# A change to a kernel

A Trainium2 kernel in raw Bass. Each change is traced through the code before it is run; then its result is given, and at the end why.

## The inputs

From the reference program:

~~~python
D_MODEL = 1024
BATCH = 1
SEQ = 1024
DEPTH = 1
GLA_HEADS = 4
GLA_DV = D_MODEL // GLA_HEADS
GLA_DK = GLA_DV // 2
GLA_RANK = 16
GLA_TAU = 16.0
GLA_CHUNK = 64
SWA_HD = 64
SWA_HEADS = D_MODEL // SWA_HD
SWA_KV_HEADS = 2
SWA_WINDOW = 128
ROPE_DIM = SWA_HD // 4
ROPE_THETA = 500000.0
D_FF = 2816
CONV_W = 3
N_BRANCH = 2
LN_EPS = 1e-5
RMS_EPS = 1e-6
ALPHA = (2.0 * DEPTH) ** 0.25
BETA = (8.0 * DEPTH) ** -0.25
N_MOD = 6
SPLITS = (
    GLA_HEADS * GLA_DK,
    GLA_HEADS * GLA_DK,
    GLA_HEADS * GLA_DV,
    GLA_HEADS * GLA_DV,
    GLA_RANK,
    SWA_HEADS * SWA_HD,
    SWA_KV_HEADS * SWA_HD,
    SWA_KV_HEADS * SWA_HD,
    N_BRANCH * D_MODEL,
)
D_IN = sum(SPLITS)
SPLIT_POINTS = tuple(int(v) for v in np.cumsum(SPLITS)[:-1])
_first_inputs = first_inputs
_narrow_inputs = first_inputs
DEPTH_2 = 2
GRID_W = 64
CTX_LEN = 256
N_EVEN = (DEPTH_2 + 1) // 2
N_ODD = DEPTH_2 // 2
NORM_EPS = 1e-6
ROPE_BASE = 10000.0
RET_HEADS = 8
RET_HD = 64
RWKV_HEADS = 8
def setup_inputs(seed=0):
    out = dict(first_inputs(seed))
    for name, value in second_inputs(seed + 1).items():
        if name != "x":
            out[name + "_2"] = value
    return out
def setup_inputs(seed=0):
    import zlib
    import numpy as np
    out = dict(_drawn_inputs(seed))
    spreads = {}
    factors = {}
    for name, (base, spread) in spreads.items():
        noise = np.random.default_rng([zlib.crc32(name.encode()), seed]).standard_normal(out[name].shape)
        drawn = base * np.exp(spread * noise) if base else spread * noise
        out[name] = __import__('jax').numpy.asarray(drawn.astype(out[name].dtype))
    for name, factor in factors.items():
        out[name] = (out[name] * factor).astype(out[name].dtype)
    return out
~~~

## The kernel

This version passes the check below. Parts that the changes do not touch are left out, as marked.

~~~python
import math
from collections import namedtuple
from contextlib import ExitStack, contextmanager
import numpy as np
import concourse.bass as bass
from concourse import mybir
F32 = mybir.dt.float32
I32 = mybir.dt.int32
U32 = mybir.dt.uint32
F32R = mybir.dt.float32r
ALU = mybir.AluOpType
ACT = mybir.ActivationFunctionType
# ... lines 13 to 16 left out
SEQ = 1024
NT = SEQ // P
# ... lines 19 to 25 left out
DMA = 16
# ... lines 27 to 32 left out
def stage(nc, name, *signals):
    sems = {s: nc.alloc_semaphore(f"{name}_{s}") for s in signals}
    reset_spent(nc)
    with ExitStack() as mem:
        def sb(label, shape, dt=F32):
            return mem.enter_context(nc.sbuf_tensor(f"{name}_{label}", shape, dt))
        def ps(label, shape=(P, 512), dt=F32):
            return mem.enter_context(nc.psum_tensor(f"{name}_{label}", list(shape), dt))
        with nc.Block(no_gpsimd_drain=True) as block:
            yield block, namedtuple("Signals", signals)(**sems), sb, ps
    SPENT.extend(sems.values())
# ... lines 44 to 54 left out
def gemm_units(s, sb, ps, hi, lo, w, strips, plan, slots=12, pad=0):
# ... lines 56 to 60 left out
    acc = [ps(f"g_acc{i}") for i in range(2)]
# ... lines 62 to 65 left out
    first = [min(u for u in range(units) if plan[u].strip == st) for st in range(len(strips))] + [units]
# ... lines 67 to 147 left out
def late_tiles(s, sb, ident, late, cols, hi, lo, pt, steps, affine=None, rows_in=None, norm="rms"):
# ... lines 149 to 254 left out
GH, GDK, GDV, CH = 4, 128, 256, 64
# ... lines 256 to 258 left out
def project_stage(nc, name, ident, parts, w, tiles, kinds, hi=None, lo=None, gates=None, alpha=1.0, affine=None, norm="rms", final=None, late=None):
    n = len(tiles)
    whole = n - 1 if late else n
# ... lines 262 to 266 left out
    with stage(nc, name, "const", "cols", "w0", "w1", "w2", "w3", "w_hi", "w_lo", "x_even", "x_odd", "z_even", "z_odd", "silu", "gated", "turned", "y_hi", "y_lo", "mm", "r_out", "res_even", "res_odd", "var", "std", "normed", "root", "xn", "back", "h", "h_hi", "h_lo", "kept_even", "kept_odd") as (block, s, sb, ps):
# ... lines 268 to 287 left out
        acc = [[ps(f"acc{i}{j}") for j in range(2)] for i in range(2)]
        pb = [ps(f"pb{i}") for i in range(2)]
# ... lines 290 to 447 left out
        def _(dve):
# ... lines 449 to 478 left out
            def step(what, t):
# ... lines 480 to 534 left out
                if what == "lo" and hi is not None:
                    dve.wait_ge(s.h_hi, t + 1)
                    dve.tensor_tensor(lo[:, :, rows(tiles[t].row)], h[:], hi[:, :, rows(tiles[t].row)], ALU.subtract).then_inc(s.h_lo, 1)
# ... lines 538 to 546 left out
def gla_stage(nc, ident, P1, w_lr, b_lr, norm_g, t_prefix, t_suffix, t_causal, YB, Y1):
# ... lines 548 to 555 left out
    with stage(nc, "gla", "const", "init", "lr_in", "w_in", "x0", "x1", "x2", "ga_even", "ga_odd", "gb_even", "gb_odd", "lrT", "lrT_c", "z",
# ... lines 557 to 582 left out
        S = sb("S", [P, 3, GH, GDV])
        sq = sb("sq", [P, GDV])
# ... lines 585 to 594 left out
            def part(what, t):
                if what != "load":
                    return
                if t >= 3:
                    sp.wait_ge(s.kv, 2 * (t - 3) + 2)
                    sp.wait_ge(s.gated, t - 2)
                sp.dma_start(x_all[:, t % 3], P1[t * P:(t + 1) * P, 0:C_LR]).then_inc((s.x0, s.x1, s.x2)[t % 3], DMA)
# ... lines 602 to 613 left out
        def _(pool):
# ... lines 615 to 621 left out
            def part(what, t):
                par = t % 2
                if what == "out":
                    pool.wait_ge(s.added, t + 1)
                    pool.dma_start(Y1[t * P:(t + 1) * P, :], y[:, par].rearrange("p h v -> p (h v)")).then_inc((s.stored_even, s.stored_odd)[par], DMA)
                    if t + 2 < NT:
                        load(t + 2)
# ... lines 629 to 631 left out
            pool.wait_ge(s.stored_even, NT // 2 * DMA)
            pool.wait_ge(s.stored_odd, NT // 2 * DMA)
# ... lines 634 to 704 left out
        def _(act):
            def part(what, t):
# ... lines 707 to 731 left out
                if what == "square":
# ... lines 733 to 738 left out
                    act.sem_inc(s.sq, 1)
# ... lines 740 to 750 left out
            halves = [za[:, n * NT // 2:(n + 1) * NT // 2] for n in range(2)]
# ... lines 752 to 758 left out
        def _(dve):
            scale = float(GDK) ** -0.5
            def part(what, t):
                x, par = x_all[:, t % 3], t % 2
                if what == "dmid":
# ... lines 764 to 767 left out
                    dve.tensor_tensor(dmid[:], cum, mid[:].broadcast_to([P, 2 * GH, CH]), ALU.subtract).then_inc(s.dmid, 1)
# ... lines 769 to 807 left out
                if what == "var":
                    dve.wait_ge(s.sq, t + 1)
                    dve.tensor_scalar(ss[:], ss[:], 1.0 / GDV, 1e-6, ALU.mult, ALU.add).then_inc(s.var, 1)
                if what == "y":
# ... lines 812 to 814 left out
                    if t >= 2:
                        dve.wait_ge((s.stored_even, s.stored_odd)[par], t // 2 * DMA)
# ... lines 817 to 830 left out
            for t in range(NT):
                dve.wait_ge(s.ln, 2 * t // NT + 1)
                dve.scalar_tensor_tensor(g[:, t], bank[t][:], 0.0, za[:, t], ALU.min, ALU.subtract).then_inc(s.g, 1)
            in_order(part)
SH, SHD, SKV = 16, 64, 2
NEG = -1.0e30
ROPE_F = 8
TWO_PI = 2.0 * math.pi
PI_1 = 6.28125
PI_2 = float(np.float32(TWO_PI - PI_1))
PI_3 = float(np.float32(TWO_PI - PI_1 - float(np.float32(TWO_PI - PI_1))))
ROUND = 12582912.0
PI_LIM = 3.1415925
def swa_tables():
    q, k = np.arange(P)[:, None], np.arange(P)[None, :]
    prev = np.where(k > q, 0.0, NEG)
    cur = np.where(k <= q, 0.0, NEG)
    mask = np.concatenate([prev, cur], 1).astype(np.float32)
# ... lines 849 to 854 stand in the diff
    dve.tensor_scalar(turns, turns, ROUND, None, ALU.add)
    dve.drain()
    dve.tensor_scalar(turns, turns, ROUND, None, ALU.subtract)
    dve.drain()
    dve.scalar_tensor_tensor(out, turns, -PI_1, ang, ALU.mult, ALU.add)
    dve.drain()
    dve.scalar_tensor_tensor(out, turns, -PI_2, out, ALU.mult, ALU.add)
    dve.drain()
    dve.scalar_tensor_tensor(out, turns, -PI_3, out, ALU.mult, ALU.add)
    dve.drain()
    if quarter:
        dve.tensor_scalar(out, out, quarter * TWO_PI, None, ALU.add)
        dve.drain()
    dve.tensor_scalar(out, out, PI_LIM, -PI_LIM, ALU.min, ALU.max)
    dve.drain()
# ... lines 870 to 881 left out
def in_stage(nc, ident, t_eye, padded, src, w_first, b_first, w_in, P1, pos, sinks, t_mask, t_first, t_freq, YB, conds, mods):
    with stage(nc, "g_in", "id_in", "zero", "pad_out", "c_in", "c_silu", "f0", "f1", "f2", "f3", "f4", "f5", "f6", "f7", "bias_T", "row_mm", "rows", "cond", "silu", "rows_in", "cols_T", "cols", "in0", "in1", "in2", "var", "std", "xn", "in_T", "h", "h_hi", "h_lo",
               "m_even", "m_odd", "mb0", "mb1", "mb2", "mb3", "m_acc", "m_mm", "m_res", "m_out_even", "m_out_odd", "const", "init", "arg", "table", "x_even", "x_odd", "roped", "turned", "qkT", "scores", "s_free",
               "neg_max", "probs", "p_turned", "p_copied", "pv", "y", "stored", *G_SIGNALS) as (block, s, sb, ps):
        G = 4
        with nc.sbuf_tensor("g_in_first", [P, KC, 2 * D], F32) as first_w:
# ... lines 888 to 896 left out
        ang = sb("ang", [P, NT, ROPE_F])
        turns = sb("turns", [P, NT, ROPE_F])
        arg = sb("arg", [P, 2, NT, 1, ROPE_F])
# ... lines 900 to 931 left out
        po = ps("po", [P, 2 * G, SHD])
# ... lines 933 to 1039 left out
        def _(pe):
# ... lines 1041 to 1095 left out
            def turn(t):
# ... lines 1097 to 1132 left out
        def _(act):
# ... lines 1134 to 1190 left out
            def unit(u):
# ... lines 1192 to 1194 left out
                if u == SWA_FROM - 2:
                    act.wait_ge(s.arg, 1)
                    act.activation(cs[:], arg[:], ACT.Sin).then_inc(s.table, 1)
# ... lines 1198 to 1356 left out
def ffn_up_stage(nc, ident, hi, lo, left, cols, X1, cv, w_up, conv_w, conv_b, fT):
    with stage(nc, "up", "taps_in", "taps_T", "taps", "w_in", "hi_done", "lo_done", "mm", "act_c", "conv", "gelu", "ps_free", "w_a", "w_b", "w_c", "w_d", "first_hi", "first_lo", *LATE_SIGNALS) as (block, s, sb, ps):
# ... lines 1359 to 1363 left out
        acc = [[ps(f"acc{i}{j}", [P, SEQ]) for j in range(2)] for i in range(2)]
# ... lines 1365 to 1394 left out
        def _(pe):
# ... lines 1396 to 1402 left out
            def whole(par):
# ... lines 1404 to 1499 left out
def down_stage(nc, ident, fT, raw, cols, w, x_in, ctx, X2, gate, affine, kinds, hi, lo):
    blocks = len(PASSES) * FC
    after = blocks + 2
# ... lines 1503 to 1528 left out
    with stage(nc, "down", "const", "cols", "raw_even", "raw_odd", "f_hi", "w_hi", "f_lo", "w_lo", "mm", "evac", "x_even", "x_odd", "var", "std",
# ... lines 1530 to 1541 left out
        acc = [[ps(f"acc{i}{j}") for j in range(2)] for i in range(3)]
# ... lines 1543 to 1654 left out
        def _(dve):
# ... lines 1656 to 1698 left out
            def piece(what, n):
                line, xt = lines[n], x(n)
                first = line.acc is not None
# ... lines 1702 to 1733 left out
                if what == "low":
                    rw = rows(line.pos)
                    dve.wait_ge(s.h_hi, n + 1)
                    dve.tensor_tensor(lo[:, :, rw], h, hi[:, :, rw], ALU.subtract).then_inc(s.h_lo, 1)
# ... lines 1738 to 1746 left out
def even_stage(nc, ident, hi, lo, rest, cols, X2, affine, w_in, U2, U2q, mu, w0, w2, a0, a2, kk_w, ka, rk_w, PC, PD):
# ... lines 1748 to 1750 left out
    with stage(nc, "g_even", "mu_in", "rows", "q_done", "q_out0", "q_out1", "q_out2", "q_out3", "rows_in", "const", "late_const", "x_even", "x_odd", "near", "mixed", "keyed", "root", "tanh", "turned", "tT",
# ... lines 1752 to 1754 left out
        with ExitStack() as early:
            first = lambda label, shape: early.enter_context(nc.sbuf_tensor(f"g_even_{label}", shape, F32))
# ... lines 1757 to 1780 left out
        sq = ring[0][:].rearrange("p (h d) -> p h d", d=HD)
# ... lines 1782 to 1826 left out
            def part(what, t):
                if what == "fetch" and t == 0:
                    load_near(0)
                    load_x(0)
                if what == "fetch_x" and t == 0:
                    shift_stored(sp, 1)
                    load_x(1)
                if what == "rv":
                    tile = slice(t * P, (t + 1) * P)
                    sp.wait_ge(s.mixed, t + 1)
                    sp.dma_start(PC[tile, 0:512], x[:, t % 2, 0:512]).then_inc(rv_out[t % 2], DMA)
                    sp.dma_start(PC[tile, 512:1024], x[:, t % 2, 1024:1536]).then_inc(rv_out[t % 2], DMA)
                    if t + 1 < NTA:
                        load_near(t + 1)
                if what == "result" and t + 2 < NTA:
                    load_x(t + 2)
# ... lines 1843 to 1869 left out
            def part(what, t):
                tile = slice(t * P, (t + 1) * P)
                if what == "okk_out":
                    pool.wait_ge(s.okk, t + 1)
                    pool.dma_start(PC[tile, 1024:1536], okk[:]).then_inc(s.okk_kept, DMA)
                if what == "result":
                    pool.wait_ge(s.scaled_out, t + 1)
                    pool.wait_ge(s.od_done, t + 1)
                    pool.dma_start(PD[:, tile, :].rearrange("d p n -> p d n"), od[:].rearrange("p d a n -> p d (a n)")).then_inc(s.od_kept, DMA)
                if what == "sums":
                    pool.wait_ge(s.k_done, t + 1)
                    pool.dma_start(PC[tile, 1536:], dots[:]).then_inc(s.dots_kept, DMA)
# ... lines 1882 to 1896 left out
            def part(what, t):
                if what == "turn":
                    pe.wait_ge(s.tanh, t + 1)
                    if t:
                        pe.wait_ge(s.freed, 4 * t)
                    for n in range(2):
                        op = pe.transpose(pT[:, n, :], td[:, n, :], ident[:])
                    op.then_inc(s.turned, 1)
                if what == "lora":
                    if t == 0:
                        pe.wait_ge(s.const, 8 * DMA)
                    pe.wait_ge(s.tT, t + 1)
                    pe.wait_ge(s.root, t + 1)
                    for n, d in ((0, 0), (0, 1), (1, 0), (1, 1)):
                        half = slice(d * 64, (d + 1) * 64)
                        pe.matmul(ring[2 * n + d][:], tT[half, n, :], lw[half, n, :], start=True, stop=True).then_inc(s.ring, 1)
# ... lines 1913 to 2044 left out
def retention_tables():
# ... lines 2046 to 2048 left out
    ang = np.concatenate([(t // 64).astype(np.float32)[:, None] * inv, (t % 64).astype(np.float32)[:, None] * inv], -1).astype(np.float32)
# ... lines 2050 to 2058 left out
def retention_stage(nc, ident, U2, decay, t_rope, t_dist, t_qpos, t_kpos, YB2, t_feats, w1, b1, f1, w2h, b2, f2, HID):
    FIRST = (("turn", 1), ("copy", 1), ("kd", 1), ("kv", 1), ("keep", 1), ("rotate", 2), ("dist", 0), ("am", 0), ("score", 1), ("silu", 1), ("forward", 0), ("load", 5))
    SECOND = (("backward", 2), ("place", 2), ("qd", 2), ("out", 1), ("square", 0), ("var", 0), ("root", 0), ("y", 0), ("store", 0))
    def in_order(part):
        for t in range(-1, NTA):
# ... lines 2064 to 2067 left out
                elif 0 <= t + later < NTA and (what != "rotate" or t + later >= NTC):
                    part(what, t + later)
            if t == -1:
# ... lines 2071 to 2087 stand in the diff
        am = sb("am", [P, NTA, 2, 4, P])
        qT = sb("qT", [P, NTA, 4, P])
        kT = sb("kT", [P, 2, 4, P])
# ... lines 2091 to 2093 left out
        qd = sb("qd", [P, 2, 2, 4, P])
# ... lines 2095 to 2109 left out
        sq = sb("sq", [P, HN, HD])
        ss = sb("ss", [P, HN])
        rs = sb("rs", [P, HN, 1])
        y = sb("y", [P, 2, HN, HD])
        feats = sb("feats", [33, SEQ])
# ... lines 2115 to 2123 stand in the diff
        pa = [ps(f"pa{i}", [P, 4, P]) for i in range(2)]
        po = [ps(f"po{i}", [P, 4, P]) for i in range(2)] + [pk]
        qk_in = (s.qk0, s.qk1, s.qk2, s.qk3)
        v_in = (s.v0, s.v1, s.v2, s.v3, s.v4)
        @block.sync
        def _(sp):
            def part(what, t):
                if what == "load":
                    if t >= 4:
                        sp.wait_ge(s.turned, t - 3)
                        sp.wait_ge(s.k_dec, t - 3)
                    sp.dma_start(qk[:, t % 4], U2[t * P:(t + 1) * P, 0:1024]).then_inc(qk_in[t % 4], DMA)
                if what == "out" and t == 0:
                    sp.wait_ge(s.sine, 8)
                    sp.dma_start(HID, hid).then_inc(s.hid_kept, DMA)
                if what == "store":
                    u = BWD_ORDER[t]
                    sp.wait_ge(s.y, t + 1)
                    sp.dma_start(YB2[u * P:(u + 1) * P, 0:512], y[:, t % 2].rearrange("p h d -> p (h d)")).then_inc((s.stored_even, s.stored_odd)[t % 2], DMA)
# ... lines 2143 to 2154 left out
            sp.wait_ge(s.stored_even, NTA // 2 * DMA)
            sp.wait_ge(s.stored_odd, NTA // 2 * DMA)
            sp.wait_ge(s.hid_kept, DMA)
        @block.gpsimd
        def _(pool):
# ... lines 2160 to 2164 left out
            def part(what, t):
                if what == "forward" and t == 0:
                    pool.wait_ge(s.qk, 2)
                    pool.dma_start(z[:], U2[:, U_RZ:U_WZ].rearrange("(t p) n -> p t n", p=P)).then_inc(s.z_in, DMA)
                if what == "forward" and t:
                    pool.wait_ge(s.kv_out, t + 1)
# ... lines 2171 to 2176 stand in the diff
                        pool.wait_ge(s.y_done, t - 1)
                    for a in range(2):
                        e = slice(a * HD, (a + 1) * HD)
                        if u:
                            pool.tensor_copy(st[e, par, 0, :, e], kv[e, u - 1, 0])
                        if t:
                            pool.tensor_copy(st[e, par, 1, :, e], kv[e, BWD_ORDER[t - 1], 1])
                    pool.drain()
                    pool.sem_inc(s.state, 1)
            pool.dma_start(feats[:], t_feats).then_inc(s.f_const, DMA)
            pool.dma_start(w1s[:], w1).then_inc(s.f_const, DMA)
            pool.dma_start(w2s[:], w2h).then_inc(s.f_const, DMA)
            for n, v in enumerate((b1, f1, b2, f2)):
                pool.dma_start(f_cols[:, n:n + 1], v.rearrange("(p a) -> p a", a=1), allow_slow_non_contiguous=True).then_inc(s.f_const, DMA)
# ... lines 2191 to 2196 left out
        def _(pe):
            def part(what, t):
                if what == "turn":
# ... lines 2200 to 2204 left out
                    for half, dst in ((0, pq), (512, pk)):
# ... lines 2206 to 2217 left out
                if what == "score":
                    pe.wait_ge(s.qk, t + 1)
                    if t:
                        pe.wait_ge(s.am, t)
                    for h in range(HN):
# ... lines 2223 to 2237 stand in the diff
                    pe.wait_ge(s.state, t + 1)
                    if t == 0:
                        pe.wait_ge(s.am, NTA)
# ... lines 2241 to 2243 left out
                    for b in range(4):
                        for d in sides:
                            pe.matmul(po[t % 3][:, b, :], qd[:, par, d, b, :], st[:, par, d, b, :], start=d == sides[0], stop=False)
                        for a in range(2):
                            op = pe.matmul(po[t % 3][:, b, a * HD:(a + 1) * HD], am[:, u, a, b, :], v[:, u, (2 * b + a) * HD:(2 * b + a + 1) * HD], start=False, stop=a == 1)
# ... lines 2249 to 2251 left out
        def _(act):
            def part(what, t):
                if what == "copy":
# ... lines 2255 to 2258 left out
                    act.activation(kT[:, t % 2], pk[:], ACT.Copy).then_inc(s.qk, 1)
                if what == "keep":
                    act.wait_ge(s.kv, t + 1)
                    for d in range(2):
                        for a in range(2):
                            e = slice(a * HD, (a + 1) * HD)
# ... lines 2265 to 2274 left out
                if what == "q_exp":
                    for d in range(2):
                        for b in range(4):
# ... lines 2278 to 2287 stand in the diff
                        op = act.activation(z[:, 2 * n:2 * n + 2], z[:, 2 * n:2 * n + 2], ACT.Silu)
                    op.then_inc(s.silu, 1)
                if what == "square":
                    act.wait_ge(s.y_done, t + 1)
                    if t:
                        act.wait_ge(s.y, t)
                    for h in range(HN):
                        act.activation(sq[:, h], po[t % 3][:, h // 2, h % 2 * HD:(h % 2 + 1) * HD], ACT.Square, accum_out=ss[:, h:h + 1])
                    act.drain()
                    act.sem_inc(s.sq, 1)
                if what == "root":
                    act.wait_ge(s.var, t + 1)
                    act.activation(rs[:, :, 0], ss[:], ACT.Sqrt).then_inc(s.std, 1)
            act.wait_ge(s.const, 2 * DMA)
            for a in range(2):
                e = slice(a * HD, (a + 1) * HD)
# ... lines 2304 to 2311 left out
        def _(dve):
            def part(what, t):
                if what == "rotate":
# ... lines 2315 to 2320 left out
                    for n, (u, w) in enumerate(((a, cos), (b, sin), (a, sin), (b, cos))):
                        dve.tensor_tensor(tmp[:, n], u, w, ALU.mult)
                    dve.drain()
                    dve.tensor_tensor(a, tmp[:, 0], tmp[:, 1], ALU.subtract)
# ... lines 2325 to 2327 left out
                if what == "kd":
                    dve.wait_ge(qk_in[t % 4], (t // 4 + 1) * DMA)
                    if t >= 2:
                        dve.wait_ge(s.kv, t - 1)
                    keys = qk[:, t % 4, 512:1024].rearrange("p (h d) -> p h d", d=HD)
# ... lines 2333 to 2350 stand in the diff
                        m = dist[:, 2 * d + 1:2 * d + 2, :].broadcast_to([P, HN, P])
                        dve.scalar_tensor_tensor(dtmp[:, d], dtmp[:, d], HD ** -0.5, m, ALU.mult, ALU.mult)
                    dve.drain()
# ... lines 2354 to 2361 left out
                if what == "qd":
# ... lines 2363 to 2368 left out
                    for d in range(2):
                        op = dve.tensor_tensor(qd[:, par, d], qT[:, u], qdec[:, d], ALU.mult)
                    op.then_inc(s.q_dec, 1)
                if what == "var":
                    dve.wait_ge(s.sq, t + 1)
                    dve.tensor_scalar(ss[:], ss[:], 1.0 / HD, 1e-6, ALU.mult, ALU.add).then_inc(s.var, 1)
                if what == "y":
                    u, par = BWD_ORDER[t], t % 2
                    dve.wait_ge(s.std, t + 1)
                    dve.reciprocal(rs[:], rs[:])
# ... lines 2379 to 2384 stand in the diff
                    dve.drain()
                    dve.tensor_tensor(y[:, par], y[:, par], z[:, u].rearrange("p (h d) -> p h d", d=HD), ALU.mult).then_inc(s.y, 1)
                    dve.drain()
# ... lines 2388 to 2399 left out
def hyena_filter_stage(nc, HID, t_decay, w3, t_fwd, KS):
    BLOCKS = 4
    K2 = NT // 2
    def order():
        yield "table", (0, 0)
        yield "pair", 0
        yield "split", (0, 0)
# ... lines 2407 to 2435 stand in the diff
        so = sb("so", [P, 2, 2, HYW])
        with nc.sbuf_tensor("hy_w3s", [P, 2 * SEQ], F32) as w3s:
            pass
        zt = sb("zt", [P, 4, HYW])
        w3p = sb("w3p", [P, 2 * SEQ])
        rows_ = sb("rows", [P, NT, P], F32R)
        m_hi = sb("m_hi", [P, 2 * SEQ], F32R)
        m_lo = sb("m_lo", [64, 2 * SEQ], F32R)
        dec = sb("dec", [P, K2, 2, HYW])
        zh = sb("zh", [P, 2, NT, HYW], F32R)
        zl = sb("zl", [P, 2, NT, HYW], F32R)
        w = sb("w", [P, 2, NT, P])
        th = sb("th", [P, 2, FCH, NT, P], F32R)
        tl = sb("tl", [P, 2, FCH, NT, P], F32R)
# ... lines 2450 to 2452 left out
        acc = [[ps(f"acc{n}{r}") for r in range(2)] for n in range(2)]
        halves = (slice(0, 64), slice(64, P))
# ... lines 2455 to 2457 left out
        def _(sp):
            def load_w(i):
                n, c = divmod(i, FCH)
                if i >= 2:
# ... lines 2462 to 2470 stand in the diff
            load_w(1)
            sp.dma_start(dec[:, 1:], by_row[:, 1:]).then_inc(s.dec_in, DMA)
            for i in range(2, 2 * FCH):
                load_w(i)
# ... lines 2475 to 2481 stand in the diff
                    pool.tensor_tensor(zl[:, b % 2, k], zsrc, zh[:, b % 2, k], ALU.subtract).then_inc(s.z_lo, 1)
                if what == "out":
                    b, c = at
                    n = b % 2
                    pool.wait_ge(s.s_out, FCH * b + c + 1)
                    pool.dma_start(KS[b // 2, c * P:(c + 1) * P, n * 2 * HYW:(n + 1) * 2 * HYW], so[:, c % 2].rearrange("p a c -> p (a c)")).then_inc((s.ks_even, s.ks_odd)[c % 2], DMA)
            in_order(part)
            for n in range(2):
                pool.wait_ge((s.ks_even, s.ks_odd)[n], BLOCKS * FCH // 2 * DMA)
        @block.tensor
        def _(pe):
            def rows_of(b, k):
                i, r, k2 = call(b, k), k // K2, k % K2
                cols = slice(b * HYW, (b + 1) * HYW)
                if i >= 4:
                    pe.wait_ge(s.scaled, i - 3)
                pe.matmul(fil[i % 4][:], rows_[:, 2 * k2 + r, :], m_hi[:, cols], start=True, stop=False)
                pe.matmul(fil[i % 4][:], rows_[halves[0], 2 * k2 + r, :], m_lo[:, cols], start=False, stop=True).then_inc(s.w3_mm, 1)
            def part(what, at):
                if what == "pair":
                    if at == 0:
                        pe.wait_ge(s.hid_lo, 1)
                        pe.wait_ge(s.w3_lo, 1)
                    for n in range(2):
                        rows_of(2 * at + n, 0)
                if what == "chunk":
                    rows_of(*at)
# ... lines 2509 to 2515 stand in the diff
                    for r in range(2):
                        for k2 in range(K2):
                            k = r * K2 + k2
                            pe.matmul(acc[u % 2][r][:], th[:, n, c, k, :], zh[:, b % 2, k], start=k2 == 0, stop=False)
                            pe.matmul(acc[u % 2][r][:], th[:, n, c, k, :], zl[:, b % 2, k], start=False, stop=False)
                            op = pe.matmul(acc[u % 2][r][:], tl[:, n, c, k, :], zh[:, b % 2, k], start=False, stop=k2 == K2 - 1)
                    op.then_inc(s.s_mm, 1)
            in_order(part)
        @block.scalar
        def _(act):
            def part(what, at):
                if what == "table":
                    n, c = at
                    i = FCH * n + c
                    act.wait_ge((s.w_even, s.w_odd)[i % 2], (i // 2 + 1) * DMA)
                    act.activation(th[:, n, c], w[:, i % 2], ACT.Copy).then_inc(s.t_hi, 1)
                if what == "split":
                    b, k = at
                    if k == 0:
                        act.wait_ge(s.first, b // 2 + 1)
                    else:
                        act.wait_ge(s.scaled, call(b, k) + 1)
                    if b >= 2:
                        act.wait_ge(s.s_mm, FCH * (b - 1))
                    zsrc = zt[:, b % 2] if k == 0 else zt[:, 2 + (7 * b + k - 1) % 2]
                    act.activation(zh[:, b % 2, k], zsrc, ACT.Copy).then_inc(s.z_hi, 1)
                if what == "out":
                    u = FCH * at[0] + at[1]
                    act.wait_ge(s.s_mm, u + 1)
                    if u >= 2:
                        act.wait_ge(s.s_out, u - 1)
                    act.activation(odd[:, u % 2], acc[u % 2][1][:], ACT.Copy).then_inc(s.odd_out, 1)
            act.wait_ge(s.hid_in, 2 * DMA)
            act.activation(flat_tile(hid_hi, halves[1]), by_tile(hid, halves[1]), ACT.Copy).then_inc(s.hid_hi, 1)
            act.activation(flat_tile(rows_, halves[0]), by_tile(hid, halves[0]), ACT.Copy).then_inc(s.hid_hi, 1)
            act.wait_ge(s.paired, 1)
            act.activation(m_hi[:], w3p[:], ACT.Copy).then_inc(s.w3_hi, 1)
            in_order(part)
        @block.vector
        def _(dve):
            def scale(b, k, to):
                r, k2 = k // K2, k % K2
                if k2 == 0 and r == 0 and b == 0:
                    dve.wait_ge(s.dec_first, DMA)
                if k == 1 and b == 0:
                    dve.wait_ge(s.dec_in, DMA)
                dve.wait_ge(s.w3_mm, call(b, k) + 1)
                dve.tensor_tensor(zt[:, to], fil[call(b, k) % 4][:], dec[:, k2, r], ALU.mult).then_inc(s.scaled, 1)
# ... lines 2564 to 2570 stand in the diff
                    dve.tensor_tensor(mean[:], zt[0:1, 0], zt[0:1, 1], ALU.add)
                    dve.drain()
                    for n in range(2):
                        dve.tensor_scalar(zt[0:1, n], mean[:], 0.5, None, ALU.mult)
                    dve.drain()
                    dve.sem_inc(s.first, 1)
                if what == "chunk":
                    b, k = at
# ... lines 2579 to 2586 stand in the diff
                    dve.wait_ge(s.t_hi, i + 1)
                    dve.tensor_tensor(tl[:, n, c], w[:, i % 2], th[:, n, c], ALU.subtract).then_inc(s.t_lo, 1)
                if what == "out":
                    u = FCH * at[0] + at[1]
                    dve.wait_ge(s.odd_out, u + 1)
                    if u >= 2:
                        dve.wait_ge((s.ks_even, s.ks_odd)[u % 2], u // 2 * DMA)
                    if u == 0:
                        dve.wait_ge(s.hid_lo, 1)
                    dve.tensor_tensor(so[:, u % 2, 0], acc[u % 2][0][:], odd[:, u % 2], ALU.add)
                    dve.tensor_tensor(so[:, u % 2, 1], acc[u % 2][0][:], odd[:, u % 2], ALU.subtract)
                    dve.drain()
                    dve.sem_inc(s.s_out, 1)
            dve.wait_ge(s.w3_in, 2 * DMA)
            for o in range(2):
                ahead, back = (w3s[:, (2 * o + n) * HYW:(2 * o + n + 1) * HYW] for n in range(2))
# ... lines 2603 to 2605 left out
            dve.sem_inc(s.paired, 1)
            dve.wait_ge(s.hid_hi, 2)
            dve.tensor_tensor(flat_tile(rows_, halves[1]), by_tile(hid, halves[1]), flat_tile(hid_hi, halves[1]), ALU.subtract).then_inc(s.hid_lo, 1)
            dve.wait_ge(s.w3_hi, 1)
            dve.tensor_tensor(m_lo[:], w3p[halves[0]], m_hi[halves[0]], ALU.subtract).then_inc(s.w3_lo, 1)
# ... lines 2611 to 2623 left out
        before = (j < t) if d == 0 else (j > t)
# ... lines 2625 to 2637 left out
def rwkv_stage(nc, ident, PC, PD, t_sums, t_ends, t_pairs, t_level, t_eye16, AD, TD, RW, U2, ln_w, ln_b, YB2):
# ... lines 2639 to 2642 left out
    halves = [slice(0, HD), slice(HD, P)]
# ... lines 2644 to 2670 left out
        for at in range(-3, UNITS):
# ... lines 2672 to 2679 left out
        for what, n in FINAL:
# ... lines 2681 to 2690 left out
    with stage(nc, "rwkv", "summing", "const", "init", "in_f", "in_b", "v_f", "v_b", "gsum", "before", "exps", "gain", "ew", "turned0", "turned1", "turned_out", "cleared", "amat", "a_out", "mc",
# ... lines 2692 to 2717 left out
        T = sb("T", [P, HN, HD])
# ... lines 2719 to 2833 left out
            def part(what, n, i, d):
                if what == "gain" and n >= 2:
                    pool.wait_ge(s.exps, 2 * n + 2)
                    wait(pool, s.mc, n - 3)
                    pool.tensor_tensor(gain[:, n % 4], ecol[:, (n - 2) % 4, :, 0], ecol[:, n % 4, :, 1], ALU.mult)
                    pool.drain()
                    pool.sem_inc(s.gain, 1)
                if what == "out_out":
                    pool.wait_ge(s.o_out, n + 1)
                    pool.dma_start(RW[d, tokens(i, d), :], O[:]).then_inc((s.stored_f, s.stored_b)[d], DMA)
                if what == "y_bonus":
                    pool.wait_ge(s.y_const, 2 * DMA)
                    if n >= K8:
                        pool.wait_ge(own_z[n], 3 * DMA)
                    else:
                        pool.wait_ge(s.y_in_z, (n + 1) * (3 * DMA))
                    pool.tensor_tensor(v_in(n), v_in(n), ydots[:, d].broadcast_to([P, HN, HD]), ALU.mult)
                    pool.drain()
                    vf = v_in(n).rearrange("p h d -> p (h d)")
                    pool.tensor_tensor(vf, vf, yw[:, 1], ALU.add)
                    pool.drain()
                    pool.sem_inc(s.y_bonus, 1)
                if what == "y_end":
                    pool.wait_ge(s.y_done, n + 1)
                    pool.dma_start(YB2[i * P:(i + 1) * P, 512:1024], yx[:, d]).then_inc((s.y_stored_even, s.y_stored_odd)[d], DMA)
# ... lines 2859 to 2864 left out
        def _(pe):
            pe.wait_ge(s.summing, 2 * DMA)
            def part(what, n, i, d):
# ... lines 2868 to 2878 left out
                if what in ("turn0", "turn1"):
                    first, turned = (0, s.turned0) if what == "turn0" else (2, s.turned1)
# ... lines 2881 to 3167 left out
HYW = 512
NFREQ = SEQ
HALF = NFREQ // 2
FCH = HALF // P
GRID_C, GRID_R = 64, 16
WIN_R, WIN_C = 8, 16
def hyena_tables():
# ... lines 3175 to 3177 left out
    ang = (np.float32(2.0 * math.pi / SEQ) * np.arange(SEQ, dtype=np.float32)[:, None] * bands[None]).astype(np.float32)
    feats = np.concatenate([t, np.cos(ang), -np.sin(ang)], -1).astype(np.float32).T.copy()
# ... lines 3180 to 3188 left out
    before, behind = np.ones((P, NT), np.float32), np.ones((P, NT), np.float32)
    before[0, 0] = 0.0
# ... lines 3191 to 3195 left out
def odd_stage(nc, ident, hi, lo, left, cols, H1, w_in, U3, U3p, KV3, cw, cb, t_edges, VX, rpb, t_hot, BIAS):
# ... lines 3197 to 3200 left out
    with stage(nc, "g_odd", "const", "x_in", "own", "sides", "y_done", "stored", "tab_in", "init", "tab_T", "tab", "hot_even", "hot_odd", "b_mm", "b_out", "b_stored",
# ... lines 3202 to 3217 left out
        pb = ps("pb")
# ... lines 3219 to 3374 left out
def hyena_na_stage(nc, ident, t_fwdb, t_inv, VX, KS, hy_bias, ZO, U3, KV3, BIAS, NA):
# ... lines 3376 to 3400 left out
    with stage(nc, "mix", "z_in", "z_hi", "z_lo", "w_0", "w_1", "w_2", "w_3", "conv_mm", "t_hi", "t_lo", "odd_out", "read", "ks_even", "ks_odd", "ks_read", "prod", "mixed", "b_row", "zb", "g_even", "g_odd",
               "y_done", "z_even", "z_odd", "kq_in", "kq_T", "kq", "v_in", "b_in", "s_mm", "neg_max", "probs", "p_turned", "p_out", "pv", "y", "stored") as (block, s, sb, ps):
        zh = sb("zh", [P, 2, NT // 2, HYW], F32R)
        zl = sb("zl", [P, 2, NT // 2, HYW], F32R)
# ... lines 3405 to 3411 left out
        first = sb("first", [P, 2, 2, 2, HYW])
# ... lines 3413 to 3432 left out
        acc = [ps(f"acc{i}") for i in range(3)]
# ... lines 3434 to 3577 left out
        def _(pe):
# ... lines 3579 to 3620 left out
            def convolve(c):
                b = block_at(c)
                if b.f is not None:
# ... lines 3624 to 3636 left out
                    t_hi, t_lo = (v[:, c % 2].rearrange("p (k q) -> p k q", q=P) for v in (th, tl))
# ... lines 3638 to 3677 left out
        def _(act):
            def scaled(dst, src, j):
# ... lines 3680 to 3855 left out
def tables():
    prefix, suffix, causal = gla_tables()
    mask, first, freq = swa_tables()
    rope, dist, q_pos, k_pos = retention_tables()
    sums, ends, pairs, level, eye16 = rwkv_tables()
    feats, decay, fwd, inv, fwdb = hyena_tables()
# ... lines 3862 to 3869 left out
def split_pair(nc, name, tokens):
    with nc.sbuf_tensor(f"{name}_hi", [P, KC, tokens], F32R) as hi, nc.sbuf_tensor(f"{name}_lo", [P, KC, tokens], F32R) as lo:
        yield hi, lo
def program(nc, T):
# ... lines 3874 to 3898 left out
    with nc.sbuf_tensor("ident", [P, P], F32) as ident:
# ... lines 3900 to 3911 left out
        with split_pair(nc, "h3", ALL) as (hi, lo):
          with nc.sbuf_tensor("rest", [P, 2, 4, 256], F32) as rest, nc.sbuf_tensor("mod_cols", [P, 2, 3, KC], F32) as cols:
# ... lines 3914 to 3933 left out
def kernel(**inputs):
# ... lines 3935 to 3938 left out
    for name, a in list(inputs.items()) + list(tables().items()):
        a = np.ascontiguousarray(a)
        arrays[f"in_{name}"] = a
        T[name] = nc.dram_tensor(f"in_{name}", a.shape, mybir.dt.from_np(a.dtype), kind="ExternalInput").ap()
    T["out"] = nc.dram_tensor("out_y", (1, SEQ, D), F32, kind="ExternalOutput").ap()
# ... lines 3944 to 3946 left out
~~~

## The check

Each version is built for the chip and then run in the instruction-level simulator with its race detector on. The run must end, and the outputs must be finite and agree with the reference within bounds. A version can fail by a data race, a semaphore race, a deadlock, NaN or inf, wrong values, a read of memory that it has not written, or a refusal by the build. The simulator fills memory that was never written with NaN and refuses most reads of bytes that still belong to an earlier tile.

## Change 1, to the kernel above

~~~diff
--- before.py
+++ after.py
@@ -849,6 +849,22 @@
     first = np.concatenate([np.full((P, P), NEG), cur], 1).astype(np.float32)
     freq = (500000.0 ** (-(np.arange(0, 16, 2, dtype=np.float32) / 16))).astype(np.float32)
     return mask, first, np.tile(freq, NT)[None, :]
+def pool_reduced(pool, out, ang, turns, whole):
+    pool.tensor_scalar(turns, ang, 1.0 / TWO_PI, None, ALU.mult)
+    pool.drain()
+    pool.tensor_scalar(turns, turns, ROUND, None, ALU.add)
+    pool.drain()
+    pool.tensor_scalar(turns, turns, ROUND, None, ALU.subtract)
+    pool.drain()
+    for n, turn in enumerate((PI_1, PI_2, PI_3)):
+        pool.tensor_scalar(whole, turns, -turn, None, ALU.mult)
+        pool.drain()
+        pool.tensor_tensor(ang, ang, whole, ALU.add)
+        pool.drain()
+    pool.tensor_scalar(ang, ang, PI_LIM, None, ALU.min)
+    pool.drain()
+    pool.tensor_scalar(out, ang, -PI_LIM, None, ALU.max)
+    pool.drain()
 def reduced_sine(dve, out, ang, turns, quarter):
     dve.tensor_scalar(turns, ang, 1.0 / TWO_PI, quarter, ALU.mult, ALU.add)
     dve.drain()
@@ -2071,17 +2087,21 @@
                 part("dist_exp", 0)
             if t == 4:
                 part("q_exp", 0)
-            if t in (0, 4):
-                part("hid_mm", t // 4)
+            if 0 <= t - 2 < 8:
+                part("sine", t - 2)
+            if t == -1:
+                part("net", 0)
+            if 0 <= t - 3 < 4:
+                part("net", t - 2)
             if 0 <= t < 8:
-                part("hid", t)
+                part("angle", t)
         for n in range(-2, NTA):
             for what, later in SECOND:
                 if 0 <= n + later < NTA:
                     part(what, n + later)
     with stage(nc, "ret", "const", "pos_in", "rope", "z_in", "exps", "dec", "kdec", "gch", "dmat", "q_exp", "qk0", "qk1", "qk2", "qk3", "v0", "v1", "v2", "v3", "v4",
                "rot", "turned", "qk", "k_dec", "kv", "kv_out", "scores", "am", "silu", "state", "q_dec", "y_done", "sq", "var", "std", "y",
-               "stored_even", "stored_odd", "f_const", "h_mm", "arg", "sine", "hid_kept") as (block, s, sb, ps):
+               "stored_even", "stored_odd", "f_const", "h_mm", "ang", "arg", "sine", "hid_kept") as (block, s, sb, ps):
         qk = sb("qk", [P, 4, 1024])
         v = sb("v", [P, NTA, 512])
         z = sb("z", [P, NTA, 512])
@@ -2115,9 +2135,12 @@
         w1s = sb("w1s", [33, 64])
         w2s = sb("w2s", [64, 64])
         f_cols = sb("f_cols", [64, 4])
-        ang, turns = (qd[0:64].rearrange("p a d b t -> p (a d b t)")[:, n * SEQ:(n + 1) * SEQ] for n in range(2))
-        arg = y[0:64].rearrange("p a h d -> p (a h d)")
+        ang, turns, whole = (y[0:64].rearrange("p a h d -> p (a h d)")[:, n:m] for n, m in ((0, 512), (512, 768), (768, 1024)))
+        arg = sq[0:64].rearrange("p h d -> p (h d)")
+        two = lambda t: slice(t % 2 * 256, (t % 2 + 1) * 256)
         hid = work[0:64, 0:SEQ]
+        net_out = lambda q: po[q % 2][0:64].rearrange("p b t -> p (b t)")[:, q // 2 * 256:(q // 2 + 1) * 256]
+        first_out = lambda q: po[q // 2][0:64].rearrange("p b t -> p (b t)")[:, q % 2 * 256:(q % 2 + 1) * 256]
         pkv = [ps(f"pkv{i}", [P, 4, P]) for i in range(2)]
         pq = ps("pq", [P, 4, P])
         pk = ps("pk", [P, 4, P])
@@ -2171,6 +2194,12 @@
                     follow(t, t - 1, 0)
                 if what == "backward" and 0 < t < NTA - 1:
                     follow(BWD_ORDER[t], BWD_ORDER[t - 1], 1)
+                if what == "angle":
+                    pool.wait_ge(s.ang, t + 1)
+                    if t >= 2:
+                        pool.wait_ge(s.sine, t - 1)
+                    pool_reduced(pool, arg[:, two(t)], ang[:, two(t)], turns, whole)
+                    pool.sem_inc(s.arg, 1)
                 if what == "place":
                     u, par = BWD_ORDER[t], t % 2
                     if t >= 2:
@@ -2223,15 +2252,15 @@
                         half = slice(h % 2 * HD, (h % 2 + 1) * HD)
                         op = pe.matmul(pa[h % 2][:, h // 2, :], kT[half, t % 2, h // 2, :], qT[half, t, h // 2, :], start=True, stop=True)
                     op.then_inc(s.scores, 1)
-                if what == "hid_mm":
-                    if t == 0:
-                        pe.wait_ge(s.f_const, 7 * DMA)
-                    else:
-                        pe.wait_ge(s.sine, 4)
+                if what == "net" and t == 0:
+                    pe.wait_ge(s.f_const, 7 * DMA)
                     for hf in range(2):
-                        c = slice(hf * 512, (hf + 1) * 512)
-                        op = pe.matmul(po[hf][0:64].rearrange("p b t -> p (b t)"), w2s[:] if t else w1s[:], hid[:, c] if t else feats[:, c], start=True, stop=True)
+                        op = pe.matmul(po[hf][0:64].rearrange("p b t -> p (b t)"), w1s[:], feats[:, hf * 512:(hf + 1) * 512], start=True, stop=True)
                     op.then_inc(s.h_mm, 1)
+                if what == "net" and t:
+                    pe.wait_ge(s.sine, t)
+                    pe.wait_ge(s.ang, (2, 4, 5, 6)[t - 1])
+                    pe.matmul(net_out(t - 1), w2s[:], hid[:, (t - 1) * 256:t * 256], start=True, stop=True).then_inc(s.h_mm, 1)
                 if what == "out":
                     u, par = BWD_ORDER[t], t % 2
                     pe.wait_ge(s.q_dec, t + 1)
@@ -2278,10 +2307,10 @@
                             act.activation(qdec[:, d, b, :], qpos[:, d, :], ACT.Exp, scale=lg_half[:, d, b:b + 1])
                     act.drain()
                     act.sem_inc(s.q_exp, 1)
-                if what == "hid":
+                if what == "sine":
                     c = slice(t % 4 * 256, (t % 4 + 1) * 256)
                     act.wait_ge(s.arg, t + 1)
-                    act.activation(hid[:, c], arg[:, c], ACT.Sin).then_inc(s.sine, 1)
+                    act.activation(hid[:, c], arg[:, two(t)], ACT.Sin).then_inc(s.sine, 1)
                 if what == "silu" and t == NTA - 1:
                     act.wait_ge(s.z_in, DMA)
                     for n in range(NTA // 2):
@@ -2333,18 +2362,14 @@
                     for d in range(2):
                         op = dve.tensor_tensor(kd[:, t % 2, d].rearrange("p (h d) -> p h d", d=HD), keys, kdec[:, d].broadcast_to([P, HN, HD]), ALU.mult)
                     op.then_inc(s.k_dec, 1)
-                if what == "hid":
-                    c, n = slice(t % 4 * 256, (t % 4 + 1) * 256), t // 4
-                    dve.wait_ge(s.h_mm, n + 1)
+                if what == "angle":
+                    n = t // 4
+                    dve.wait_ge(s.h_mm, t - 2 if n else 1)
                     if t == 0:
                         dve.wait_ge(s.f_const, 7 * DMA)
-                    if n:
-                        dve.wait_ge(s.sine, t - 3)
-                    acc = po[t % 4 // 2][0:64].rearrange("p b t -> p (b t)")[:, t % 2 * 256:(t % 2 + 1) * 256]
-                    dve.tensor_scalar(ang[:, c], acc, f_cols[:, 2 * n:2 * n + 1], f_cols[:, 2 * n + 1:2 * n + 2], ALU.add, ALU.mult)
-                    dve.drain()
-                    reduced_sine(dve, arg[:, c], ang[:, c], turns[:, c], 0.0)
-                    dve.sem_inc(s.arg, 1)
+                    if t >= 2:
+                        dve.wait_ge(s.arg, t - 1)
+                    dve.tensor_scalar(ang[:, two(t)], net_out(t - 4) if n else first_out(t), f_cols[:, 2 * n:2 * n + 1], f_cols[:, 2 * n + 1:2 * n + 2], ALU.add, ALU.mult).then_inc(s.ang, 1)
                 if what == "dist_mask":
                     dve.wait_ge(s.dmat, 1)
                     for d in range(2):
@@ -2379,6 +2404,7 @@
                     dve.drain()
                     if t == 0:
                         dve.wait_ge(s.silu, 1)
+                        dve.wait_ge(s.arg, 8)
                     if t >= 2:
                         dve.wait_ge((s.stored_even, s.stored_odd)[par], t // 2 * DMA)
                     dve.tensor_tensor(y[:, par], po[t % 3][:].rearrange("p b (a d) -> p (b a) d", a=2), rs[:].broadcast_to([P, HN, HD]), ALU.mult)
@@ -2407,29 +2433,35 @@
         for k in range(1, NT):
             yield "chunk", (0, k)
             yield "split", (0, k)
-            if k < FCH:
-                yield "table", (0, k)
+            if k % 2 == 0:
+                yield "low", (0, k - 1)
+        yield "low", (0, NT - 1)
+        yield "table", (0, 1)
         for u in range(BLOCKS * FCH):
             b, c = divmod(u, FCH)
-            yield "spec", (b, c)
             if u:
                 yield "out", divmod(u - 1, FCH)
-            if b == 0:
-                yield "table", (1, c)
             if b + 1 < BLOCKS:
-                for k in (2 * c, 2 * c + 1):
+                for k in range(3 * c, min(3 * c + 3, NT)):
                     if k:
                         yield "chunk", (b + 1, k)
                     elif b % 2:
                         yield "pair", (b + 1) // 2
                     yield "split", (b + 1, k)
+            if u + 2 < 2 * FCH:
+                yield "table", divmod(u + 2, FCH)
+            yield "spec", (b, c)
         yield "out", (BLOCKS - 1, FCH - 1)
     def in_order(part):
         for what, at in order():
             part(what, at)
     def call(b, k):
         return 16 * (b // 2) + (1 + k + 7 * (b % 2) if k else b % 2)
-    with stage(nc, "hy", "hid_in", "w3_in", "dec_first", "dec_in", "w_even", "w_odd", "hid_hi", "hid_lo", "paired", "w3_hi", "w3_lo", "w3_mm", "scaled", "first", "z_hi", "z_lo", "t_hi", "t_lo",
+    def by_vector(b, k):
+        return b == 0 and k % 2 == 1
+    def lows(b, k):
+        return k // 2 + 1 if b == 0 else NT // 2 + NT * (b - 1) + k + 1
+    with stage(nc, "hy", "hid_in", "w3_in", "dec_first", "dec_in", "w_even", "w_odd", "hid_hi", "hid_lo", "paired", "w3_hi", "w3_lo", "w3_mm", "scaled", "first", "z_hi", "z_lo", "z_lo_dve", "t_hi", "t_lo",
                "s_mm", "odd_out", "s_out", "ks_even", "ks_odd") as (block, s, sb, ps):
         with nc.sbuf_tensor("hy_hid", [P, SEQ], F32) as hid, nc.sbuf_tensor("hy_hid_hi", [P, NT, P], F32R) as hid_hi:
             pass
@@ -2462,9 +2494,9 @@
                     sp.wait_ge(s.t_lo, i - 1)
                 sp.dma_start(w[:, i % 2], t_fwd[c][:, :, n, :]).then_inc((s.w_even, s.w_odd)[i % 2], DMA)
             for e in halves:
+                sp.dma_start(w3s[e], w3).then_inc(s.w3_in, DMA)
+            for e in halves:
                 sp.dma_start(hid[e], HID).then_inc(s.hid_in, DMA)
-            for e in halves:
-                sp.dma_start(w3s[e], w3).then_inc(s.w3_in, DMA)
             by_row = t_decay.rearrange("(t p r) c -> p t r c", p=P, r=2)
             sp.dma_start(dec[:, 0], by_row[:, 0]).then_inc(s.dec_first, DMA)
             load_w(0)
@@ -2475,7 +2507,7 @@
         @block.gpsimd
         def _(pool):
             def part(what, at):
-                if what == "split":
+                if what == "split" and not by_vector(*at):
                     b, k = at
                     zsrc = zt[:, b % 2] if k == 0 else zt[:, 2 + (7 * b + k - 1) % 2]
                     pool.wait_ge(s.z_hi, NT * b + k + 1)
@@ -2509,7 +2541,8 @@
                 if what == "spec":
                     b, c = at
                     u, n = FCH * b + c, b % 2
-                    pe.wait_ge(s.z_lo, NT * (b + 1))
+                    pe.wait_ge(s.z_lo, lows(b, NT - 1))
+                    pe.wait_ge(s.z_lo_dve, NT // 2)
                     pe.wait_ge(s.t_lo, FCH * n + c + 1)
                     if u >= 2:
                         pe.wait_ge(s.s_out, u - 1)
@@ -2564,7 +2597,7 @@
             def part(what, at):
                 if what == "pair":
                     if at:
-                        dve.wait_ge(s.z_lo, NT + 1)
+                        dve.wait_ge(s.z_lo, lows(1, 0))
                     for n in range(2):
                         scale(2 * at + n, 0, n)
                     dve.drain()
@@ -2579,8 +2612,13 @@
                     j = 7 * b + k - 1
                     if j >= 2:
                         pb, pk = divmod(j - 2, 7)
-                        dve.wait_ge(s.z_lo, NT * pb + pk + 2)
+                        if not by_vector(pb, pk + 1):
+                            dve.wait_ge(s.z_lo, lows(pb, pk + 1))
                     scale(b, k, 2 + j % 2)
+                if what == "low":
+                    b, k = at
+                    dve.wait_ge(s.z_hi, NT * b + k + 1)
+                    dve.tensor_tensor(zl[:, b, k], zt[:, 2 + (k - 1) % 2], zh[:, b, k], ALU.subtract).then_inc(s.z_lo_dve, 1)
                 if what == "table":
                     n, c = at
                     i = FCH * n + c
~~~

### Trace

1. Hunks in order.
- `pool_reduced`: new range reduction on GpSimd, in `ang`, `turns`, `whole`, `out`.
- Retention `in_order`: `sine` at t-2, `net` 0 at t=-1, `net` 1..4 at t=3..6, `angle` 0..7. New semaphore `ang`.
- Views: `ang`, `turns`, `whole` lie in `y` columns 0:512, 512:768, 768:1024; `arg` lies in `sq`; `net_out` and `first_out` lie in `po[0]`, `po[1]`.
- Pool gains `angle`; PE `hid_mm` becomes `net`; ACT `hid` becomes `sine`; DVE `hid` shrinks to one `tensor_scalar`; DVE `y` gains a wait on `s.arg` 8.
- Hyena `order`: `low` parts, tables two ahead, chunks 3 per step, `spec` last. `by_vector`, `lows`, semaphore `z_lo_dve`.
- SP loads `w3s` before `hid`. Pool skips odd k of block 0. PE, `pair` and `chunk` waits are recounted. DVE gains `low`.

2. `pool_reduced`: every dependent pair has a `pool.drain()` between, and operands are SBUF float32 on partitions 0..63. PSUM, which GpSimd cannot touch, is not an operand. Adding and subtracting ROUND are separate instructions, so the rounding survives. PI_1, PI_2, PI_3 are subtracted as product then add. The PI_1 product is exact for small turn counts, and the two smaller terms round far below any plausible bound. The clamp is kept. The old quarter was 0.0, so nothing is lost.

3. Space and bounds in retention. `y` is 2*8*64 = 1024 columns, matching 512+256+256; `sq` is 512 columns, matching two 256 slots. `sq` and `y` are separate `sb` tensors, and no earlier definition can be a view of them. SBUF does not grow.

4. Deadlock by order, retention. NTA is 10 (1024+256 tokens). Trips by iteration:
- t=-1: PE `net` 0 waits `f_const` 7*DMA. Feats, w1, w2 and four columns make seven, issued before the Pool's parts. `h_mm`=1.
- t=0: DVE angle 0 waits `h_mm` 1, `ang`=1; Pool then `arg`=1.
- t=2: ACT sine 0 waits `arg` 1. DVE angle 2 waits `arg` 1. Pool angle 2 waits `sine` 1, placed earlier in the same iteration.
- t=3: `net` 1 waits `sine` 1 and `ang` 2; `h_mm`=2.
- t=4: `net` 2 waits `sine` 2 and `ang` 4 (angle 3, iteration 3). DVE angle 4 waits `h_mm` 2.
- t=6: `net` 4 waits `sine` 4 (sine 3, iteration 5) and `ang` 6 (angle 5, iteration 5).
- t=7: angle 7 waits `h_mm` 5. t=9: sine 7 waits `arg` 8. SP then gets `sine` 8.
Each wait names an item earlier in the common order, so there is no cycle among these.

5. Are the PSUM banks of `po` kept apart? `net` 1 writes `po[0]` 0:256 after `ang` 2, when angles 0 and 1 have read it; angles 2 and 3 read `po[1]`. `net` 2 writes `po[1]` after `ang` 4; angle 4 reads `po[0]`. `net` 3 writes `po[0]` 256:512 after `ang` 5, so angle 4 is finished and angle 5 reads `po[1]`. `net` 4 writes `po[1]` after `ang` 6, with angle 5 finished. By the Trainium skill's PSUM page a collision goes by bank and quadrant, and `start=True` clears bits, not data. Angle 6 still finds its half, and no group stays open. `pe.wait_ge(s.ang, (2, 4, 5, 6)[t - 1])` closes it.

6. `hid` reuse: sine 4 rewrites columns 0:256 that `net` 1 reads. Sine 4 needs `arg` 5, which needs `ang` 5, which needs `h_mm` 2, the end of `net` 1. Sine 7 against `net` 4 runs the same way through `h_mm` 5. The backing `work` has left-out lines; its old use by `hid` began earlier and had the same final reader, the HID store waiting on `sine` 8.

7. Slots of `ang` and `arg`: DVE angle t waits `arg` t-1, so Pool has finished t-2 in that slot, including its in-place adds. Pool angle t waits `sine` t-1, so sine t-2 has read its `arg` slot. `turns` and `whole` are Pool-only and drained.

8. Handover in the second half: does DVE write `y` while Pool scratches there? The first `y` write follows `dve.wait_ge(s.arg, 8)`, after every reduction, and slot 1 comes later still. `sq` is written by ACT `square` after sine 7 on the same FIFO engine, which had waited `arg` 8. `out` 0 writes `po[0]` after `q_dec` 1, an increment of a DVE instruction behind angle 7 on a strict FIFO engine, and after `am`. `qd` no longer carries scratch, so its writes lose a hazard.

9. Hyena order, NT=8, FCH=4. Start: table 0, pair 0, split (0,0); chunk and split k=1..7 with low 1 after k=2, low 3 after 4, low 5 after 6, then low 7, table 1. At u=0: split (1,0), chunks and splits (1,1),(1,2), table 2, spec 0. At u=1: out 0, k=3,4,5, table 3, spec 1. At u=2: k=6,7, table 4. At u=3: `range(9, 8)` is empty. At u=4: out 3, pair 1, split (2,0), chunks (2,1),(2,2). Calls run 0,1,2..8,9..15,16,17, as `call` gives them. Tables stop at index 7.

10. Counts of `z_lo`: Pool does (0,0),(0,2),(0,4),(0,6), giving 4, then 8 per block. `lows(0,7)`=4; `lows(1,0)`=5; `lows(3,7)`=28. `z_lo_dve` reaches 4 = NT//2. Spec 0 therefore sees all eight `zl` and, since each low half waited `z_hi`, all eight `zh`.

11. Slot reuse in `zt` 2 and 3. chunk(0,3), j=2, reuses (0,1)'s slot; no semaphore, since `by_vector` holds. Is its reader ahead? `low` (0,1) is issued after chunk 2 on DVE and waits `z_hi`, so ACT's read is complete. `low` then reads before the following write on the same engine; the skill's VectorE page says the next operation does not start until the pipe empties, and its warning concerns read-after-write. The read-after-write here, `scale` into `low`, is ordered via `scaled`, ACT, and `z_hi`. chunk(0,4) waits `lows(0,2)`=2; chunk(1,1) waits `lows(0,6)`=4; chunk(1,2) follows low (0,7); chunk(1,3) waits `lows(1,1)`=6. All name the right reader. `pair` 1 waits 5, past Pool's reads of (0,0) and (1,0).

12. `zh`/`zl` reuse by block 2: split (2,k) waits `s_mm` 4, and specs 0..3 are issued before. Those specs waited both low semaphores, so DVE's `zl` writes and `zh` reads are ordered before the rewrite.

13. Other waits. Spec u waits `t_lo` u+1 for u<8, with table u issued at step u-2. `s_out` u-1 comes from DVE out u-2 in step u-1. ACT out u-1 needs `s_mm` u, from the previous step. SP `load_w(i)` waits `t_lo` i-1 without depending on later items. The moved `w3s` loads keep their semaphore and destination, and `w3_in`, `hid_in` still wait two DMAs each. `zt`, if it lies over `w3s`, is written only after the pairing on DVE. `low` uses float32 and F32R inputs with F32R output in SBUF, as the table subtraction does.

14. Forecast: no fault appears. The riskiest new access is the DVE rewrite of a `zt` slot right after `low`, closed by FIFO order with `dve.wait_ge(s.z_hi, NT * b + k + 1)`. The Pool scratch in `y` is closed by the wait on `s.arg` 8. Left-out aliases of `work` keep a small doubt. The version should pass.

Verdict before the run: it passes the check (chance of passing: 88 in 100).

### Result

The version failed with a data race.

~~~text
RaceCondition: Single-core race (core 0)
WRITE(ret_sq) without proper synchronization with prior op READ(ret_sq) which is Activation instruction #1439, but this WRITE is only synchronized with Activation instructions through #1433.
Prior Instruction I-20436 : ACT Activation wait:S[ret_arg]>=7 out=[dt.float32@ret_work_set+512:[[2048, 64], [1, 256]]] in=[dt.float32@ret_sq_set:[[512, 64], [1, 256]], 0, 1, 0] func=ActivationFunctionType.Sin  update:S[ret_sine]++1
Current Instruction I-20440 : ACT Activation wait:S[ret_y_done]>=1 out=[dt.float32@ret_sq_set:[[512, 128], [1, 64]], dt.float32@ret_ss_set:[[8, 128], [1, 1]]] in=[dt.float32@ret_po0_set:[[512, 128], [1, 64]], 0, 1, 0] func=ActivationFunctionType.Square 
~~~

## Trying a fix

The message's prior read is ACT's `Sin` on `sq[0:64]`, columns 0:256, waiting `ret_arg` 7: sine 6, instruction #1439. The current write is the first `Square`, into columns 0:64, after `ret_y_done` 1; its waits cover ACT only through #1433. The change moved `arg` into `sq`, and step 8 relied on the FIFO, which orders issue but does not make a later instruction wait for an earlier one's completion. Sine 7 reads columns 256:512, which heads 4 to 7 overwrite, so the first square needs `s.sine` 8; waiting once there covers both halves. The same slip stands in hyena: `chunk` rewrites the `zt` slot that DVE's own `low` read, and skips the wait where `by_vector` holds. Chunks (0,3), (0,5), (0,7), (1,2) follow lows 1, 3, 5, 7 and need `z_lo_dve` 1, 2, 3, 4, which is `pk // 2 + 1`.

~~~diff
--- before.py
+++ after.py
@@ -2321,4 +2321,6 @@
                     if t:
                         act.wait_ge(s.y, t)
+                    if t == 0:
+                        act.wait_ge(s.sine, 8)
                     for h in range(HN):
                         act.activation(sq[:, h], po[t % 3][:, h // 2, h % 2 * HD:(h % 2 + 1) * HD], ACT.Square, accum_out=ss[:, h:h + 1])
@@ -2613,5 +2615,7 @@
                     if j >= 2:
                         pb, pk = divmod(j - 2, 7)
-                        if not by_vector(pb, pk + 1):
+                        if by_vector(pb, pk + 1):
+                            dve.wait_ge(s.z_lo_dve, pk // 2 + 1)
+                        else:
                             dve.wait_ge(s.z_lo, lows(pb, pk + 1))
                     scale(b, k, 2 + j % 2)
~~~

All eight sines precede square 0 in ACT's order, and 8 is the final count of `s.sine`, so the wait closes both halves of `sq` without a cycle. Each counted `low` is issued before the chunk that waits for it, so the hyena waits cannot block either. No memory or increment is added. What remains is a fault that the first one hid, most likely through the left-out uses of `work` or the hyena aliases. Chance of passing: 86 in 100.

The patched version passed the check.

The run confirms that the two waits together satisfy the check; the patched version was not run on a chip. `act.wait_ge(s.sine, 8)` orders the squares after the last sine's read. It gives up any overlap of sine 7 with the first four Squares of `square` 0. The `z_lo_dve` hunk was not tested alone, so its need is not proven. No further place to mend shows in the printed lines.

## Why change 1 failed

The deciding rule comes from the message: program order on ACT does not order a write after an earlier read for this check. `act.wait_ge(s.arg, 8)` on sine 7 does not help, since Pool angle 7 waits for `s.sine` 6, which is sine 5. Before the change `arg` lay in `y`, so the Squares on ACT did not write the bytes that the sines read.

Chip harm is unclear. The Trainium skill calls ScalarE's queue strict FIFO, yet says that back-to-back ACTIVATEs overlap by about 93 ns.

The trace in hindsight. Step 8 went wrong. It closed the place with "`sq` is written by ACT `square` after sine 7 on the same FIFO engine, which had waited `arg` 8". That `arg` 8 counts Pool's work, not ACT's reads. The printed code of the failing version has no ACT drain between sine 6 and `square` 0 (the one in `q_exp` comes before sine 6), and no printed ACT line in it waits on `s.sine`.

Step 11 repeats the error: it closed the DVE rewrite of `zt` after `low` by FIFO order, and the skill's VectorE page adds that a next operation not held starts earlier. Step 14 names this as the riskiest access and closes it with the same argument. Before the change the reader of each low half was Pool, and `dve.wait_ge(s.z_lo, NT * pb + pk + 2)` waited for it in every chunk with `j >= 2`. The message stops before that place. By the same rule the failing version likely fails there too (not run alone); the patched version waits there. The wait counts of steps 4, 9 and 10 stand on a recount.

To carry over. When a change moves scratch into a buffer that the same engine later overwrites, look for a drain or a semaphore chain that covers the last read; in-order issue on ACT does not satisfy this checker, and likely not on DVE either.
